# A change to a kernel

A Trainium2 kernel in Tile. Each change is traced through the code before it is run; then its result is given, and at the end why.

## The inputs

From the reference program:

~~~python
D_MODEL = 2048
BATCH = 1
SEQ = 512
DEPTH = 1
HEAD_DIM = 128
A_Q_HEADS = 8
A_KV_HEADS = 2
A_GROUP = A_Q_HEADS // A_KV_HEADS
WINDOW = 128
A_BLOCK = 128
B_HEADS = 8
GRID_W = 64
WIN_H = 8
WIN_W = 16
Q_COL_BLOCK = 16
K_COL_SPAN = Q_COL_BLOCK + WIN_W
D_FF = 5632
CONV_W = 3
ROPE_THETA = 10000.0
EPS = 1e-6
NEG = -1e30
A_Q_DIM = A_Q_HEADS * HEAD_DIM
A_KV_DIM = A_KV_HEADS * HEAD_DIM
B_DIM = B_HEADS * HEAD_DIM
IN_SPLITS = [A_Q_DIM, A_KV_DIM, A_KV_DIM, B_DIM, B_DIM, B_DIM, D_MODEL, D_MODEL]
IN_COLS = sum(IN_SPLITS)
kernel_name = "hybrid_window_gqa_natten_convglu"
_drawn_inputs = setup_inputs
def setup_inputs(seed: int = 0) -> dict:
    key = jax.random.key(seed)
    ks = jax.random.split(key, 20)
    f32 = jnp.float32
    def nrm(k, shape, scale):
        return jax.random.normal(k, shape, f32) * scale
    L = DEPTH
    return {
        "x": jax.random.normal(ks[0], (BATCH, SEQ, D_MODEL), f32),
        "norm_mix": 1.0 + nrm(ks[1], (L, D_MODEL), 0.02),
        "w_in": nrm(ks[2], (L, D_MODEL, IN_COLS), D_MODEL ** -0.5),
        "a_q_norm": 1.0 + nrm(ks[3], (L, HEAD_DIM), 0.02),
        "a_k_norm": 1.0 + nrm(ks[4], (L, HEAD_DIM), 0.02),
        "a_sink": nrm(ks[5], (L, A_Q_HEADS), 0.5),
        "b_q_norm": 1.0 + nrm(ks[6], (L, HEAD_DIM), 0.02),
        "b_k_norm": 1.0 + nrm(ks[7], (L, HEAD_DIM), 0.02),
        "b_rpb": nrm(ks[8], (L, B_HEADS, 2 * WIN_H - 1, 2 * WIN_W - 1), 0.1),
        "w_branch_a": nrm(ks[9], (L, A_Q_DIM, D_MODEL), A_Q_DIM ** -0.5),
        "w_branch_b": nrm(ks[10], (L, B_DIM, D_MODEL), B_DIM ** -0.5),
        "w_out": nrm(ks[11], (L, D_MODEL, D_MODEL), D_MODEL ** -0.5),
        "norm_ffn": 1.0 + nrm(ks[12], (L, D_MODEL), 0.02),
        "w_up": nrm(ks[13], (L, D_MODEL, 2 * D_FF), D_MODEL ** -0.5),
        "conv_w": nrm(ks[14], (L, CONV_W, 2 * D_FF), CONV_W ** -0.5),
        "conv_b": nrm(ks[15], (L, 2 * D_FF), 0.01),
        "w_down": nrm(ks[16], (L, D_FF, D_MODEL), D_FF ** -0.5),
    }
def setup_inputs(seed=0):
    import zlib
    import numpy as np
    out = dict(_drawn_inputs(seed))
    spreads = {}
    factors = {'norm_mix': 8.0,
     'a_q_norm': 8.0,
     'a_k_norm': 8.0,
     'a_sink': 8.0,
     'b_q_norm': 8.0,
     'b_k_norm': 8.0,
     'b_rpb': 6.726,
     'norm_ffn': 3.904,
     'conv_b': 7.769}
    for name, (base, spread) in spreads.items():
        noise = np.random.default_rng([zlib.crc32(name.encode()), seed]).standard_normal(out[name].shape)
        drawn = base * np.exp(spread * noise) if base else spread * noise
        out[name] = __import__('jax').numpy.asarray(drawn.astype(out[name].dtype))
    for name, factor in factors.items():
        out[name] = (out[name] * factor).astype(out[name].dtype)
    return out
~~~

## The kernel

This version passes the check below. Parts that the changes do not touch are left out, as marked.

~~~python
import math
from collections import deque
from contextlib import ExitStack
from functools import partial
import concourse.bass as bass
import concourse.tile as tile
from concourse import mybir
from concourse.masks import make_identity
from concourse._compat import with_exitstack
F32 = mybir.dt.float32
F32R = mybir.dt.float32r
AF = mybir.ActivationFunctionType
ALU = mybir.AluOpType
AX = mybir.AxisListType
PSUM = bass.MemoryType.PSUM
P = 128
D = 2048
S = 512
NT = S // P
KD = D // P
D_FF = 5632
HD = 128
EPS = 1e-6
ISQ = 1.0 / math.sqrt(HD)
KEPT = (("gffn", 16), ("conv_w", 264), ("conv_b", 88))
SMALLS = (("gqb", 1), ("gkb", 1), ("sink", 8), ("gqa", 128), ("gka", 128),
          ("cos", 256), ("sin", 256), ("mask_a", 384))
N_SLOTS, N_EXTRA, N_P, N_TR, N_QR, AHEAD = 56, 8, 8, 4, 7, 400
FILL, EDGE, WARM = 124, 120, 8
FIRST_HEAD, BETWEEN_HEADS, AHEAD_OF_ROWS = 24, 9.5, 5
READY = (2, 4, 6, 9, 12, 15, 16, 16)
LOADS = 1, 2, 3, 5, 6, 7, 8, 9
FORMS = 2, 0, 1, 4, 3, 6, 5
LAST_ORDER = 0, 5, 3, 4, 2, 6, 1
SPLITS_0 = {(0, 0): (3, 4), (0, 1): (5,), (0, 2): (6, 0), (0, 4): (1,), (0, 5): (2,),
            (1, 0): (3,), (1, 1): (4,), (1, 2): (5,), (1, 3): (6,)}
SPLITS = 3, 4, 5, 7, 8, 9, 10, 11
AHEAD_OF_SPLITS = 5, 6, 7, 9, 10, 11, 12
C_QA, C_KVA, C_QB, C_KB, C_VB, C_GA, C_GB = 0, 1024, 1536, 2560, 3584, 4608, 6656
# ... lines 40 to 46 left out
):
    nc = tc.nc
    pool = lambda name, bufs, **kw: ctx.enter_context(tc.tile_pool(name=name, bufs=bufs, **kw))
    const = pool("const", 1)
    small = pool("small", 4)
    fill = pool("fill", 1)
    big = pool("big", 1)
    pool("edge", 1, side="right").tile([P, EDGE], F32, tag="edge", name="edge")
    opened = {name: ExitStack() for name in ("inner", "loads", "rest")}
    def open_(stack, name, **kw):
        return opened[stack].enter_context(
            tc.tile_pool(name=name, bufs=1, reuse_waits="tile", **kw))
    ffn = {"a": pool("wa", 1), "b": open_("inner", "wb"), "q": open_("inner", "q1")}
    tmp = {"p": open_("inner", "tmp1"), "n": 3}
    ffn["f"], ffn["bufs"], ffn["width"] = open_("loads", "f1", side="right"), 4, 7
    ffn["ahead"], ffn["limit"] = 1, -1
    extra = open_("loads", "extra", side="right")
    att = {}
    first_banks = pool("pmm", 4, space=PSUM)
    more_banks = open_("inner", "pmm1", space=PSUM)
    banks = {"mm": deque([first_banks] * 4 + [more_banks] * 4)}
    def slot(dt=F32):
        return big.tile([P, S], dt, tag="s", name="s", bufs=N_SLOTS)
    def sums_slot(j):
        if j >= N_EXTRA // 4:
            return slot(F32R)
        return extra.tile([P, S], F32R, tag="e", name="e", bufs=N_EXTRA)
    def scratch():
        return tmp["p"].tile([P, S], F32, tag="t", name="t", bufs=tmp["n"])
    def bank(tag):
        banks[tag].rotate(-1)
        bufs = 4 if tag == "mm" else N_TR
        return banks[tag][-1].tile([P, S], F32, tag=tag, name=tag, bufs=bufs)
    def dma(dst, src):
        tc.keep_in_program_order(nc.sync.dma_start(dst, src))
    def mm(o, l, r, start, stop):
        return nc.tensor.matmul(
            o, l, r, start=start, stop=stop, skip_group_check=True).ins
    gmix = const.tile([P, KD], F32, tag="gmix", name="gmix")
    tc.keep_in_program_order(nc.scalar.dma_start(gmix, norm_mix))
    warm = const.tile([P, 1], F32, tag="warm", name="warm")
    nc.vector.memset(warm, 0.0)
    ident = const.tile([P, P], F32, tag="ident", name="ident")
    make_identity(nc, ident)
    mhalf = const.tile([P, 16], F32, tag="mhalf", name="mhalf")
    nc.gpsimd.memset(mhalf, -0.5)
    ones = const.tile([P, P], F32, tag="ones", name="ones")
    nc.gpsimd.memset(ones, 1.0)
    idle = bank("mm")
    for _ in range(WARM):
        nc.tensor.matmul(idle[:, :P], ones, ones, start=True, stop=True)
    nsink = const.tile([P, 8], F32, tag="nsink", name="nsink")
    n_kept = sum(width for _, width in KEPT)
    smalls = const.tile([P, n_kept], F32, tag="smalls", name="smalls")
    fill.tile([P, FILL], F32, tag="fill", name="fill")
    part = {}
    def parts_of(held, names):
        at = 0
        for name, width in names:
            part[name] = held[:, at:at + width]
            at += width
    parts_of(smalls, KEPT)
    gffn, cb = part["gffn"], part["conv_b"]
    cw = part["conv_w"].rearrange("p (f w) -> p f w", w=3)
    def load_masks():
        masks = att["rows"].tile([P, 1184], F32, tag="masks", name="masks")
        dma(masks[:, :small_in.shape[1] - n_kept], small_in[:, n_kept:])
        parts_of(masks, SMALLS)
        for name in ("cos", "sin"):
            part[name] = part[name].rearrange("p (t f) -> p t f", t=NT)
        nc.vector.tensor_scalar(nsink, part["sink"], -1.0, None, op0=ALU.mult)
        nc.vector.tensor_scalar(part["gqb"], part["gqb"], ISQ, None, op0=ALU.mult)
        nc.vector.tensor_scalar(part["gqa"], part["gqa"], -1.0, None, op0=ALU.mult)
    steps, units, queue = [], [], deque()
    at = {"load": 0, "sums": 0, "prep": 0, "use": 0}
    keep = tc.keep_in_program_order
    def step(layout, w, cols, acts, evac, k0=0, nk=KD, before=None, pre=None, post=None):
        steps.append(partial(run_step, layout, nk, acts, evac, before, pre, post))
        for k in range(k0, k0 + nk, 2):
            rows = w[k * P:(k + 2) * P]
            units.append(Tiles(
                [rows[:, c:c + n].rearrange("(b p) n -> p b n", p=P) for c, n in cols], len(units)))
    def ready(phase, d):
        while at[phase] < len(units) and at[phase] <= min(at["use"] + d, ffn["limit"]):
            at[phase] += 1
            yield units[at[phase] - 1]
    def load_units(d):
        for u in ready("load", d):
            u.load()
    def prep_to(n, hooks=((), (), ()), **kw):
        for i in range(at["prep"], min(n, ffn["limit"]) + 1):
            load_units(i - at["use"])
            units[i].prep(*hooks, **kw)
            hooks = (), (), ()
            at["prep"] += 1
        run_all(*hooks)
    def run_all(*hooks):
        for works in hooks:
            for work in works:
                work()
# ... lines 147 to 162 left out
    def next_unit():
        u = units[at["use"]]
        at["use"] += 1
        return u
    def run_queued(n):
        with tc.high_priority(offset=AHEAD):
            for _ in range(min(n, len(queue))):
                queue.popleft()()
    timeline, clock = [], {"slot": 0}
    def plan(slot, work, *args):
        timeline.append((slot, len(timeline), partial(work, *args)))
    def run_planned(until):
        timeline.sort()
        with tc.high_priority(offset=AHEAD):
            while timeline and timeline[0][0] <= until:
                timeline.pop(0)[2]()
    def behind_unit():
        return tc.issue_after(last["pe"])
    def run_step(layout, nk, acts, evac, before, pre, post):
        if pre:
            pre()
        kpb, outs = 2, 4
        ps = [bank("mm") for _ in range(outs)]
        def product(u, o, a, k, n=slice(0, S)):
            ah, al = acts[k]
            c = slice(o * P, (o + 1) * P)
            if layout == "f":
                lh, ll, rh, rl = u.hi[:, a, c], u.lo[:, a, c], ah[:, n], al[:, n]
            else:
                lh, ll, rh, rl = ah[:, c], al[:, c], u.hi[:, a, n], u.lo[:, a, n]
            mm(ps[o][:, n], lh, rh, k == n.start == 0, False)
            mm(ps[o][:, n], lh, rl, False, False)
            last["pe"] = mm(ps[o][:, n], ll, rh, False, k == nk - 1)
        for kb in range(nk // kpb):
            if before:
                before(kb)
            u = next_unit()
            advance()
# ... lines 201 to 205 left out
            for o in range(outs):
# ... lines 207 to 209 left out
                for a in range(kpb):
                    product(u, o, a, kb * kpb + a)
                if kb == nk // kpb - 1:
                    with tc.high_priority(offset=2 * AHEAD if timeline else 0):
                        evac(o, ps[o])
        if post:
            post()
    last = {}
    def split(src, alloc=slot, g=None):
        hi, lo = alloc(F32R), alloc(F32R)
        if g is None:
            nc.scalar.copy(hi, src)
            nc.vector.tensor_tensor(lo, src, hi.bitcast(F32), ALU.subtract)
        else:
            last["act"] = nc.scalar.activation(hi, src, AF.Copy, scale=g).ins
            last["dve"] = nc.vector.scalar_tensor_tensor(
                lo, src, g, hi.bitcast(F32), op0=ALU.mult, op1=ALU.subtract).ins
        return hi, lo
    def rs_from(ss, n, count, by, eps):
        nc.vector.tensor_scalar(ss, ss, by / count, eps, op0=ALU.mult, op1=ALU.add)
        nc.gpsimd.tensor_tensor(ss, ss, mhalf[:, :n], ALU.pow)
    def square_sum(name, k, src):
        if k == 0:
            sq = sums[name] = (
                slot() if name == "m" else tmp["p"].tile([P, S], F32, tag="sq", name="sq", bufs=1))
            nc.scalar.activation(sq, src, AF.Square)
        else:
            one = scratch()
            nc.scalar.activation(one, src, AF.Square)
            nc.vector.tensor_tensor(sums[name], sums[name], one, ALU.add)
    def row_factor(name):
        sq, b = sums[name], bank("tr" if "tr" in banks else "mm")
        for t in range(NT):
            with tc.issue_after(last["pe"]):
                nc.tensor.matmul(b[:, t:t + 1], sq[:, t * P:(t + 1) * P], ones[:, :1],
                                 start=True, stop=True)
        rs = const.tile([P, NT], F32, tag="rs" + name, name="rs")
        nc.vector.tensor_scalar(rs, b[:, :NT], 1.0 / D, EPS, op0=ALU.mult, op1=ALU.add)
        if name == "m":
            for by in (1, HD):
                rows["eps", by] = const.tile([P, NT], F32, tag=f"eps{by}", name="eps")
                nc.vector.tensor_scalar(rows["eps", by], rs, by * EPS, None, op0=ALU.mult)
        nc.gpsimd.tensor_tensor(rs, rs, mhalf[:, :NT], ALU.pow)
        def spread():
            diagonal = scratch()
            for t in range(NT):
                d = diagonal[:, t * P:(t + 1) * P]
                nc.vector.tensor_scalar(d, ident, rs[:, t:t + 1], None, op0=ALU.mult)
            with tc.issue_after(last["pe"]):
                nc.tensor.matmul(b, ones, diagonal, start=True, stop=True)
            row = const.tile([P, S], F32, tag="row", name="row")
            nc.scalar.copy(row, b)
            return rs, row
        return spread
    hT, h2T, rows, sums = [], [], {}, {}
    xt, squared, stage_ends = [], [], []
    def load_xT(n):
        for k in range(len(xt), len(xt) + n):
            xt.append(slot() if k < KD - 2 else scratch())
            dma(xt[k], x_t[k * P:(k + 1) * P])
    def first_loads():
        ffn["limit"] = stage_ends[0]
        load_xT(1)
        units[0].load(pieces=2)
        keep(nc.scalar.activation(warm, warm, AF.Square))
        at["load"] = 1
        split_first = lambda: hT.append(split(xt[0], g=gmix[:, :1]))
        prep_to(0, ((split_first,),), pieces=2)
        load_xT(1)
        prep_to(1)
        load_xT(4)
    def split_hT(kb):
        done = len(hT)
        for k in range(done, READY[kb]):
            hT.append(split(xt[k], g=gmix[:, k:k + 1]))
        load_xT(min(READY[min(kb + 3, 7)] , KD) - len(xt))
        if kb == 5:
            dma(smalls, small_in[:, :n_kept])
            ffn["ahead"] = 4
        with tc.issue_after(last["act"]), tc.issue_after(last["dve"]):
            for k in range(len(squared), done):
                squared.append(square_sum("m", k, xt[k]))
    def load_row(src, queue=nc.sync):
        raw = att["rows"].tile([P, 4, HD], F32, tag="qr", name="qr", bufs=N_QR)
        keep(queue.dma_start(raw.rearrange("p h d -> p (h d)"), src))
        return raw
    def head_square(raw, nh, t, sums, by, eps, whole):
        sq = scratch().rearrange("p (h d) -> p h d", d=HD)
        rs = sums[:, t, :nh]
        if whole:
            nc.scalar.activation(sq[:, :nh], raw[:, :nh], AF.Square)
            nc.vector.tensor_reduce(rs, sq[:, :nh], AX.X, ALU.add)
        for h in range(0 if whole else nh):
            nc.scalar.activation(sq[:, h], raw[:, h], AF.Square, accum_out=rs[:, h:h + 1])
        rs_from(rs, nh, HD, by, eps)
    def head_norm(raw, nh, t, sums):
        nc.vector.tensor_tensor(
            raw[:, :nh], raw[:, :nh],
            sums[:, t, :nh].unsqueeze(2).to_broadcast([P, nh, HD]), ALU.mult)
    def rotary(raw, nh, g, t):
        nc.vector.tensor_tensor(
            raw[:, :nh], raw[:, :nh], g.unsqueeze(1).to_broadcast([P, nh, HD]), ALU.mult)
        r4 = raw.rearrange("p h (two f) -> p h two f", two=2)[:, :nh]
        a = scratch().rearrange("p (h two f) -> p h two f", two=2, f=HD // 2)[:, :nh]
        b = scratch().rearrange("p (h two f) -> p h two f", two=2, f=HD // 2)[:, :nh]
        cs = part["cos"][:, t].unsqueeze(1).unsqueeze(1).to_broadcast([P, nh, 2, HD // 2])
        sn = part["sin"][:, t].unsqueeze(1).unsqueeze(1).to_broadcast([P, nh, 2, HD // 2])
        nc.vector.tensor_tensor(a, r4, cs, ALU.mult)
        nc.vector.tensor_tensor(b, r4, sn, ALU.mult)
        nc.vector.tensor_tensor(r4[:, :, 0], a[:, :, 0], b[:, :, 1], ALU.subtract)
        nc.vector.tensor_tensor(r4[:, :, 1], a[:, :, 1], b[:, :, 0], ALU.add)
    def heads_T(tiles, h, g=None, grid=False):
        b = bank("tr")
        bv = b.rearrange("p (c r) -> p r c", r=8)
        for t in range(NT):
            o = bv[:, 2 * t:2 * t + 2] if grid else b[:, t * P:(t + 1) * P]
            with behind_unit():
                nc.tensor.transpose(o, tiles[t][:, h], ident)
        return split(b, g=g)
    class Rows:
        def __init__(self, src, nh, first, every, g=None, on_row=None, scaled=False, queue=nc.sync):
            self.src, self.nh, self.g, self.on_row, self.scaled = src, nh, g, on_row, scaled
            self.queue = queue
            self.tiles, self.loaded = [None] * NT, [None] * NT
            self.sums = small.tile([P, NT, 4], F32, tag="rq", name="rq", bufs=5)
            for t in range(NT):
                plan(first + every * t - AHEAD_OF_ROWS, self.load, t)
                plan(first + every * t, self.work, t)
        def load(self, t):
            self.loaded[t] = load_row(self.src[:, t], self.queue)
        def work(self, t):
            raw, nh = self.loaded[t], self.nh
            if self.on_row:
                self.on_row(t, raw)
            by = HD if self.scaled else 1
            head_square(raw, nh, t, self.sums, by,
                        EPS if self.g is None else rows["eps", by][:, t:t + 1], self.g is None)
            if not self.scaled:
                head_norm(raw, nh, t, self.sums)
            if self.g is not None:
                rotary(raw, nh, part[self.g], t)
            self.tiles[t] = raw
    def split_rows(vh, vl, src, rs):
        nc.scalar.activation(vh, src, AF.Copy, scale=rs)
        nc.vector.scalar_tensor_tensor(
            vl, src, rs, vh.bitcast(F32), op0=ALU.mult, op1=ALU.subtract)
    dram = pool("dram", 1, space=bass.MemoryType.DRAM)
    out_a = [dram.tile([P, S], F32, name=f"out_a{h}") for h in range(8)]
    out_b = [dram.tile([P, S], F32, name=f"out_b{h}") for h in range(8)]
    raw_v = [dram.tile([S, S], F32, name=f"raw_v{i}") for i in range(2)]
    raw_rs = dram.tile([S, 1], F32, name="raw_rs")
    raw_a = [dram.tile([P, NT, S], F32, name=f"raw_a{i}") for i in range(3)]
    raw_b = [dram.tile([P, NT, S], F32, name=f"raw_b{p}") for p in range(4)]
    def project_v(half, **kw):
        by_row = raw_v[half].rearrange("(c r) n -> r c n", r=8)
        def evac(t, ps):
            if t % 2 == 0:
                held["v"] = quad("u")
            o = held["v"][:, t % 2]
            nc.scalar.copy(o, ps)
            for r in range(2):
                nc.gpsimd.dma_start(by_row[2 * t + r], o[64 * r:64 * r + 64])
        step("t", w_in, [(C_VB + half * S, S)], hT, evac, **kw)
    def by_chunks(rows):
        return rows[64:448].rearrange("(i p) n -> p i n", p=P), rows[448:], rows[:64]
    def load_chunks(dst, rows, queue):
        for o, x in zip((dst[:, 1:], dst[:64, 0], dst[64:, 0]), by_chunks(rows)):
            keep(queue.dma_start(o, x))
    def scale_of_chunks():
        rs = rows["rs"]
        for b in range(2):
            nc.gpsimd.dma_start(
                raw_rs.rearrange("(c t b) n -> b c (t n)", t=NT, b=2)[b], rs[64 * b:64 * b + 64])
        rows["rs_v"] = const.tile([P, 4, 1], F32, tag="rs_v", name="rs_v")
        load_chunks(rows["rs_v"], raw_rs, nc.gpsimd)
    def project_b(pair, **kw):
        def evac(t, ps):
            o = scratch()
            nc.scalar.activation(o, ps, AF.Copy, scale=rows["rs"][:, t:t + 1])
            nc.scalar.dma_start(raw_b[pair][:, t], o)
        step("t", w_in, [(C_QB + pair * 256, 256), (C_KB + pair * 256, 256)], hT, evac,
             **kw)
    def heads_b(pair):
# ... lines 393 to 395 left out
        def load_v():
            held_v.append(att["rows"].tile([P, 4, 256], F32, tag="v", name="v", bufs=1))
            c = pair % 2 * 256
            load_chunks(held_v[0], raw_v[pair // 2][:, c:c + 256], nc.gpsimd)
        def head_v(h):
            x = held_v[0][:, :, h * HD:(h + 1) * HD]
            nc.vector.tensor_tensor(
                x, x, rows["rs_v"].to_broadcast([P, 4, HD]), ALU.mult)
            hi, lo = v[h] = slot(F32R), slot(F32R)
            hi, lo = (o.rearrange("p (i d) -> p i d", d=HD) for o in (hi, lo))
            nc.scalar.copy(hi, x)
            nc.vector.tensor_tensor(lo, x, hi.bitcast(F32), ALU.subtract)
        plan(first - 19, load_v)
        def head(dst, i, h, g):
            dst[i] = heads_T(r.tiles, h, part[g], grid=True)
# ... lines 411 to 418 left out
        def row_v(t, raw):
            if t % 2 == 0:
                vh.append(slot(F32R))
                vl.append(slot(F32R))
            half = slice((t % 2) * 256, (t % 2) * 256 + 256)
            split_rows(vh[-1][:, half], vl[-1][:, half],
                       raw[:, 2:].rearrange("p h d -> p (h d)"), rows["rs"][:, t:t + 1])
        def head(r, dst, h):
            dst[h] = heads_T(r.tiles, h)
# ... lines 428 to 437 left out
    BANDS = tuple(
        (max(0, j - 1) * P, (min(4, j + 2) - max(0, j - 1)) * P, 0, S, 0) for j in range(4))
    WINDOWS = (0, 256, 0, 192, 64), (64, 256, 0, S, 0), (192, 256, 0, S, 0), (256, 256, 64, S, 0)
    BAND_CHUNKS = tuple(
        (max(0, i - 1), 1, [i * P - BANDS[j][0] for j in range(max(0, i - 1), min(4, i + 2))])
        for i in range(4))
    WINDOW_CHUNKS = (0, 3, (0, P)), (0, 1, (P, 0)), (1, 1, (P, 0)), (2, 1, (P, 0))
    BAND_GROUPS, WINDOW_GROUPS = ((0, 3), (1,), (2,)), ((0, 1), (2, 3))
    class Head:
        def __init__(self, dst, at, q, k, v_at, add_bias, spans, chunks, groups, sink=None, grid=False):
            self.dst, self.q, self.k, self.v_at, self.add_bias = dst, q, k, v_at, add_bias
            self.spans, self.chunks, self.groups = spans, chunks, groups
            self.sink, self.grid, self.p, self.live, self.b = sink, grid, [], [], {}
            for n in range(2):
                plan(at + 1.5 * n, self.scores, 2 * n)
            at += BETWEEN_HEADS + 0.75
            for n in range(len(groups)):
                plan(at + 2.5 * n, self.turn, n)
                plan(at + 2.5 * n + 4, self.values, n)
        def small(self, name):
            return small.tile([P, 4], F32, tag=name, name=name)
        def scores(self, first):
# ... lines 460 to 462 left out
            for j in (first, first + 1):
# ... lines 464 to 472 left out
                s = att["p"].tile([P, 384], F32, tag="p", name="p", bufs=N_P)
# ... lines 474 to 496 left out
        def turn(self, n):
# ... lines 498 to 505 left out
            ph, pl = (
                att["heads"].tile([P, S], F32R, tag=tag, name=tag, bufs=2) for tag in ("ph", "pl"))
# ... lines 508 to 510 left out
        def values(self, n):
# ... lines 512 to 527 left out
            res = att["heads"].tile([P, S], F32, tag="o", name="o", bufs=2)
# ... lines 529 to 534 left out
    def head_b(h, at, q, k, v, i):
        held_bias = {}
        def load_bias():
            held_bias["b"] = att["heads"].tile([P, 640], F32, tag="bias", name="bias", bufs=2)
            dma(held_bias["b"], bias_b[:, h * 640:(h + 1) * 640])
        def add_bias(j, k0, n, ps, s, least):
            off = (0, 192, 192, 448)[j]
            nc.vector.tensor_tensor_reduce(
                s, ps, held_bias["b"][:, off:off + n], scale=-1.0, scalar=3e38,
                op0=ALU.add, op1=ALU.min, accum_out=least)
# ... lines 545 to 548 left out
    def head_a(h, at, q, k, v, scale, i):
        g = h // 4
        def add_bias(j, k0, n, ps, s, least):
            off = k0 - j * P + P
            nc.vector.tensor_tensor_reduce(
                s, ps, part["mask_a"][:, off:off + n], scale=scale[:, j, i:i + 1],
                scalar=nsink[:, h:h + 1], op0=ALU.add, op1=ALU.min, accum_out=least)
        def v_at(kt):
            c = (kt % 2) * 256 + g * P
            return v[0][kt // 2][:, c:c + P], v[1][kt // 2][:, c:c + P]
        Head(out_a[h], at, lambda: q[i], lambda: k[g], v_at, add_bias,
             BANDS, BAND_CHUNKS, BAND_GROUPS, sink=h)
    early, under_way, windows = deque(), deque(), []
    class Product:
        def __init__(self, w, first, kept, turn):
            self.w, self.first, self.turn = w, first, turn
            self.kept = dram.tile([P, 4, 256], F32, name=f"sums{first}") if kept else None
            self.made = self.ahead = False
        def load(self):
            self.ahead = self.made
            f = self.f = load_tile()
            dma(f[:, 0:2], self.w[:, 1])
            if self.ahead:
                dma(f[:, 2], self.w[:, 0, 0])
                dma(f[:, 3:], self.kept)
            else:
                dma(f[:, 2:4], self.w[:, 0])
        def sums(self):
            if self.ahead:
                return []
            f = self.f
            add = lambda *args: keep(nc.vector.tensor_tensor(*args, ALU.add))
            return [
                lambda: add(f[:, 4:2:-1], f[:, 1:3],
                            f[:, 3].unsqueeze(1).to_broadcast([P, 2, 256])),
                lambda: add(f[:, 6], f[:, 3], f[:, 1]),
                lambda: add(f[:, 5], f[:, 6], f[:, 0])]
        def sums_ahead(self):
            k, (a, b) = self.kept, (self.w[:, i] for i in range(2))
            twice = lambda v: v.unsqueeze(1).to_broadcast([P, 2, 256])
            add = partial(nc.gpsimd.dma_start, accum_op=ALU.add)
            yield nc.gpsimd.dma_start(k[:, 0:2], a)
            yield add(k[:, 0:2], self.w[:, :, 1])
            yield nc.gpsimd.dma_start(k[:, 2:4], twice(k[:, 0]))
            yield add(k[:, 2:4], twice(b[:, 1]))
            yield add(k[:, 2], b[:, 0])
            self.made = True
        def prep_alone(self):
            run_all(carried)
            carried.clear()
            ffn["limit"] -= 1
            self.parts = [None] * 7
            for f in LAST_ORDER:
                src, o = self.f[:, FORMS[f]], slot(F32R)
                keep(nc.scalar.copy(o[:, :256], src))
                keep(nc.vector.tensor_tensor(
                    o[:, 256:], src, o[:, :256].bitcast(F32), ALU.subtract))
                self.parts[f] = o[:, :256], o[:, 256:]
        def prep(self, *hooks):
            forms = []
            for b, (tag, n) in enumerate((("a", 4), ("b", 3))):
                run_all(hooks[b])
                at = 28 if self.turn and b else 16
                hi, lo = (
                    ffn[tag].tile(
# ... lines 614 to 623 left out
    def load_tile():
        return ffn["f"].tile(
            [P, ffn["width"], 256], F32, tag="f", name="f", bufs=ffn["bufs"])
    def make_early():
        u = at["use"]
        for begun, steps_ahead in [*under_way]:
            if (u - begun) % 2:
                continue
            step_ahead = next(steps_ahead, None)
            if step_ahead is None:
                under_way.remove((begun, steps_ahead))
            else:
                keep(step_ahead)
        if early and any(a <= u < b and (u - a) % n == 0 for a, b, n in windows):
            under_way.append((u, early.popleft().sums_ahead()))
    def quad(tag):
        return ffn["q"].tile([P, 2, S], F32, tag=tag, name=tag, bufs=2)
    def form_sums(src):
        y = src.rearrange("p j (t n) -> p (j t) n", t=2)
        one, two = (scratch().rearrange("p (t n) -> p t n", t=2) for _ in range(2))
        t = one[:, 0], one[:, 1], two[:, 0], two[:, 1]
        keep(nc.vector.tensor_tensor(
            one, y[:, 3::-3], y[:, 1].unsqueeze(1).to_broadcast([P, 2, 256]), ALU.subtract))
        keep(nc.vector.tensor_tensor(t[2], t[0], y[:, 0], ALU.add))
        keep(nc.vector.tensor_tensor(t[3], t[2], y[:, 2], ALU.subtract))
        return y, one, two
    def forms(src):
        y, one, two = form_sums(src)
        all_ = y[:, 0], y[:, 2], two[:, 1], one[:, 1], one[:, 0], two[:, 0], y[:, 3]
        res = [slot(F32R) for _ in all_]
        for i in (0, 1, 6, 4, 3, 5, 2):
            v, o = all_[i], res[i]
            nc.scalar.copy(o[:, :256], v)
            nc.vector.tensor_tensor(o[:, 256:], v, o[:, :256].bitcast(F32), ALU.subtract)
        return [(o[:, :256], o[:, 256:]) for o in res]
    def products(w, pairs, acts, evac, before=None, after=None, kept=(), total=None, layout="f", final=None):
        n, ps = len(pairs), []
        def product(u, i, f, ms=range(2)):
            (wh, wl), (ah, al) = u.parts[f], acts[i][f]
            for m in ms:
                o, s = ps[f][:, m * 256:(m + 1) * 256], slice(m * P, (m + 1) * P)
                lh, ll, rh, rl = (
                    (wh[:, s], wl[:, s], ah, al) if layout == "f" else
                    (ah[:, s], al[:, s], wh, wl))
                mm(o, lh, rh, i == m == 0, False)
                mm(o, lh, rl, False, False)
                last["pe"] = mm(o, ll, rh, False, i == n - 1 and m == 1)
# ... lines 671 to 699 left out
    class Tiles:
        at = 0, 32
        def __init__(self, w, first):
            self.w, self.first = w, first
        def load(self, pieces=1):
            self.f = load_tile()[:, :4]
            view, c = self.f.rearrange("p (b c) n -> p b (c n)", b=2), 0
            for w in self.w:
                n = w.shape[-1]
                if pieces == 1:
                    dma(view[:, :, c:c + n], w)
                else:
                    for queue, b, d, e in (
                            (nc.sync, 0, 0, 256), (nc.scalar, 0, 256, 512), (nc.sync, 1, 0, 512)):
                        keep(queue.dma_start(view[:, b, d:e], w[:, b, d:e]))
                c += n
        def sums(self):
            return []
        def prep(self, *hooks, pieces=1):
            hi, lo = (
                ffn["a"].tile(
# ... lines 721 to 735 left out
        at = 16, 16
    def tiles_by_halves(w, pairs, acts, evac, before=None, after=None):
# ... lines 738 to 763 left out
    def combine(ps, evac, total=None):
# ... lines 765 to 768 left out
        add = lambda *args: keep(nc.vector.tensor_tensor(*args))
        four = low[:, :, right] if total is None else v()
        def one():
            keep(nc.scalar.copy(p1, q1))
            add(top[:, :, left], q2, p1, ALU.add)
            keep(nc.scalar.copy(four, q5))
            if total is None:
                keep(nc.scalar.copy(low[:, :, left], q4))
            else:
                a, b = total
                add(low[:, :, left], q4, b[:, :, left], ALU.subtract)
                add(top[:, :, left], top[:, :, left], a[:, :, left], ALU.add)
                add(low[:, :, right], four, b[:, :, right], ALU.subtract)
                add(four, four, a[:, :, right], ALU.add)
        def two():
            add(v2, p1, q6, ALU.subtract)
            add(p1, v2, four, ALU.add)
            add(top[:, :, right], q3, p1, ALU.add)
            if total is not None:
                evac(0, top)
            keep(nc.vector.scalar_tensor_tensor(
                v2, q7, -1.0, v2, op0=ALU.mult, op1=ALU.subtract))
        def three():
            both = low.rearrange("p m (t n) -> p m t n", t=2)
            for m in (slice(0, 2),) if total is None else (slice(0, 1), slice(1, 2)):
                add(both[:, m], v2[:, m].unsqueeze(2).to_broadcast([P, m.stop - m.start, 2, 256]),
                    both[:, m], ALU.subtract)
            evac(top, low) if total is None else evac(1, low)
        return one, two, three
    def combine_last(ps, total, store):
# ... lines 799 to 802 left out
        (tl, tr), (ll, lr), (al, ar), (bl, br) = (
            (t[:, :, left], t[:, :, right]) for t in (top, low, *total))
        op = lambda *args: keep(nc.vector.tensor_tensor(*args))
        keep(nc.scalar.copy(p1, q1))
        op(tl, q1, al, ALU.add)
        op(v2, p1, q6, ALU.subtract)
        op(p1, v2, q5, ALU.add)
        op(lr, q5, br, ALU.subtract)
        op(tr, p1, ar, ALU.add)
        keep(nc.vector.scalar_tensor_tensor(
            v2, q7, -1.0, v2, op0=ALU.mult, op1=ALU.subtract))
        op(lr, v2, lr, ALU.subtract)
        op(ll, q4, bl, ALU.subtract)
        op(ll, v2, ll, ALU.subtract)
        store(1, low, slice(0, 512))
        op(tr, tr, q3, ALU.add)
        store(0, top, right)
        for m in range(2):
            op(tl[:, m], tl[:, m], q2[:, m], ALU.add)
            store(0, top, left, (m,))
    def begin_rows():
        opened["loads"].close()
        ffn["f"], ffn["bufs"], ffn["width"] = open_("rest", "f2", side="right"), 3, 4
        ffn["ahead"], ffn["limit"] = 3, stage_ends[1]
        att["tmp"] = open_("rest", "tmp2", side="right")
        att["rows"] = open_("rest", "rows", side="right")
        load_masks()
        prep_to(at["use"] + 1)
# ... lines 831 to 836 left out
    def begin_attention():
        opened["inner"].close()
        del ffn["q"], ffn["b"]
        tmp["p"], tmp["n"] = att["tmp"], 4
        att["heads"] = open_("rest", "heads", side="right")
        att["p"] = open_("rest", "p", side="right")
        banks["mm"] = deque([first_banks])
        banks["tr"] = deque([open_("rest", "ptr", space=PSUM)])
    def end_attention():
        run_planned(math.inf)
        opened["rest"].close()
        again = lambda name, **kw: ctx.enter_context(
            tc.tile_pool(name=name, bufs=1, reuse_waits="tile", **kw))
        ffn["f"], ffn["bufs"], ffn["width"] = again("f3", side="right"), 4, 7
        ffn["ahead"], ffn["limit"] = 4, len(units) - 1
        ffn["q"] = again("q3", side="right")
        ffn["b"] = again("wb3")
        tmp["p"], tmp["n"] = again("tmp3", side="right"), 3
        del banks["tr"]
        banks["mm"] = deque([first_banks] * 4 + [again("pmm3", space=PSUM)] * 4)
        load_units(2)
    ra, merged, oa, ob, hf, held = {}, [None] * KD, [], [], {}, {}
    gate_a, gate_b = (
        [dram.tile([P, 2, S], F32, name=f"gate_{n}{j}") for j in range(KD // 2)] for n in "ab")
    def before_gates(kb):
        if kb == 1:
            rows["m"] = row_factor("m")
        if kb == 3:
            rows["rs"], rows["m"] = rows["m"]()
            scale_of_chunks()
        form_h(kb)
    def form_h(j):
        a, b = xt[2 * j], xt[2 * j + 1]
        for i, x in enumerate((a, b)):
            keep(nc.scalar.activation(x, x, AF.Copy, scale=gmix[:, 2 * j + i:2 * j + i + 1]))
        left, right = slice(0, 256), slice(256, 512)
        add = lambda *args: keep(nc.vector.tensor_tensor(*args))
        add(b[:, right], b[:, right], a[:, right], ALU.subtract)
        add(a[:, right], a[:, left], a[:, right], ALU.subtract)
        add(a[:, left], a[:, left], b[:, right], ALU.add)
        add(b[:, left], a[:, left], b[:, left], ALU.subtract)
        highs, lows = ((sums_slot(j), sums_slot(j)) for _ in range(2))
        for hi, lo, x in zip(highs, lows, (a, b)):
            keep(nc.scalar.copy(hi, x))
            add(lo, x, hi.bitcast(F32), ALU.subtract)
        half = lambda k, c: (hT[2 * j + k][0][:, c], hT[2 * j + k][1][:, c])
        both = lambda i, c: (highs[i][:, c], lows[i][:, c])
        hf[j] = ([half(0, left), half(1, left), both(1, left), both(0, right),
                   both(1, right), both(0, left), half(1, right)])
    def load_parts(src):
        hi, lo = slot(F32R), slot(F32R)
        dma(lo.bitcast(F32), src)
        return hi, lo
    def split_parts(hi, lo):
        raw = lo.bitcast(F32)
        nc.scalar.copy(hi, raw)
        nc.vector.tensor_tensor(lo, raw, hi.bitcast(F32), ALU.subtract)
    def gate_products(blk, **kw):
        dst, c = (gate_a, gate_b)[blk // 4], C_GA + blk * 512
        def evac(*halves):
            def row_factor_on(u):
                keep(nc.vector.tensor_tensor(
                    u, u, rows["m"].unsqueeze(1).to_broadcast([P, 2, S]), ALU.mult))
            def store():
                for i, u in enumerate(halves):
                    keep(nc.scalar.activation(u, u, AF.Sigmoid))
                    nc.gpsimd.dma_start(dst[2 * (blk % 4) + i], u)
            queue.extend((wait, wait, partial(row_factor_on, halves[0]),
                          partial(row_factor_on, halves[1]), store))
        products(columns(c), range(KD // 2), hf, evac, **kw)
    def columns(c):
        return w_in[:, c:c + 512].rearrange("(d b p) (h n) -> d p b h n", b=2, p=P, h=2)
    def row_products(i, c, **kw):
        def evac(*halves):
            for h, u in enumerate(halves):
                dst = raw_a[i][:, :, h * 256:(h + 1) * 256].rearrange("p (t m) n -> p m t n", m=2)
                src = u.rearrange("p m (t n) -> p m t n", t=2)
                for m in range(2):
                    nc.gpsimd.dma_start(dst[:, m], src[:, m])
        products(columns(c), range(KD // 2), hf, evac, layout="t", **kw)
    def parts_behind(src, dst, first):
        def before(kb):
            n = 2 * (kb - first)
            if 0 <= n < 8:
                dst.extend(load_parts(o) for o in src[n:n + 2])
            for parts in dst[max(0, n - 2):max(0, n)]:
                split_parts(*parts)
        return before
    def branch_a(blk):
        def before(kb):
            if kb == 1:
                for m in range(4 * blk, 4 * blk + 4):
                    ra[m] = slot()
                    nc.gpsimd.dma_start(ra[m], gate_a[m // 2][:, m % 2])
            if blk == 3 and kb == 2:
                end_attention()
            if blk == 3:
                parts_behind(out_b, ob, 0)(kb)
        def evac(o, ps):
            m = 4 * blk + o
            nc.vector.tensor_tensor(ra[m], ps, ra[m], ALU.mult)
        step("f", w_branch_a, [(blk * 512, 512)], oa, evac, nk=8, before=before)
    def branch_b(blk):
        def before(kb):
            if blk == 0:
                parts_behind(out_b, ob, 0)(kb + 4)
            if kb == 1:
                for j in range(2):
                    held[j] = quad("a")
                    nc.gpsimd.dma_start(held[j], gate_b[2 * blk + j])
        def evac(o, ps):
            m = 4 * blk + o
            s, r = held[o // 2][:, o % 2], ra[m]
            nc.vector.tensor_tensor(s, ps, s, ALU.mult)
            nc.vector.tensor_tensor(r, r, s, ALU.add)
            merged[m] = split(r)
        step("f", w_branch_b, [(blk * 512, 512)], ob, evac, nk=8, before=before)
    project_v(0, pre=first_loads, before=split_hT)
    project_v(1, before=before_gates)
# ... lines 956 to 958 left out
        row_products(i, c, after=(
            lambda u: begin_rows() if u == 7 else None) if i == 2 else None)
# ... lines 961 to 972 left out
    total = [dram.tile([P, 2, S], F32, name=f"total{j}") for j in range(KD // 2)]
    def scale_pair(j):
        scaled[j] = quad("a")
        for i in range(2):
            m = 2 * j + i
            nc.scalar.activation(scaled[j][:, i], x2[m], AF.Copy, scale=gffn[:, m:m + 1])
    def form_pair(j):
        if j not in scaled:
            scale_pair(j)
        h2[j] = forms(scaled.pop(j))
    def project_out(n):
        def pre():
            for m in range(4 * n, 4 * n + 4):
                x2[m] = slot()
                dma(x2[m], x_t[m * P:(m + 1) * P])
        def before(kb):
            if n == 1 and kb in (2, 5):
                form_pair(0 if kb == 2 else 1)
            if n == 2 and kb == 3:
                scale_pair(2)
                scale_pair(3)
            if n == 3 and kb in (2, 4, 6):
                form_pair({2: 2, 4: 3, 6: 4}[kb])
        def evac(o, ps):
            m = 4 * n + o
            nc.vector.tensor_tensor(x2[m], ps, x2[m], ALU.add)
            nc.gpsimd.dma_start(total[m // 2][:, m % 2], x2[m])
            square_sum("f", m, x2[m])
# ... lines 1001 to 1004 left out
    act = [dram.tile([P, 8, 256], F32, name=f"act{j}") for j in range(pairs_ff)]
    def scale(u):
        keep(nc.vector.tensor_tensor(
            u, u, rows["f"].unsqueeze(1).to_broadcast([P, 2, S]), ALU.mult))
    class Conv:
        def __init__(self, u, idx):
            self.u, self.idx = u, idx
        def middle(self):
            u, self.o, first = self.u, quad("o"), quad("a")
            for m in range(2):
                i = self.idx + m
                keep(nc.scalar.activation(
                    self.o[:, m], u[:, m], AF.Identity, bias=cb[:, i:i + 1], scale=cw[:, i, 1:2]))
                keep(nc.scalar.activation(first[:, m], u[:, m], AF.Copy, scale=cw[:, i, 0:1]))
            keep(nc.gpsimd.dma_start(
                self.o[:, :, 1:], first[:, :, :S - 1], accum_op=ALU.add))
        def last(self):
            third = quad("a")
            for m in range(2):
                keep(nc.scalar.activation(
                    third[:, m], self.u[:, m], AF.Copy, scale=cw[:, self.idx + m, 2:3]))
            keep(nc.gpsimd.dma_start(
                self.o[:, :, :S - 1], third[:, :, 1:], accum_op=ALU.add))
    parts = [range(7), range(7, 14), range(14, pairs_ff)]
# ... lines 1029 to 1031 left out
    FORM_OF = 0, 7, 1, 6, 4, 3, 5, 2
    VALUES, SUMS = (0, 2), (4, 6)
    def load_act(part, n, blocks=None):
        if 0 <= n < len(parts[part]):
            if n == len(acts[part]):
                acts[part].append(([None] * 8, deque()))
            for b in blocks or (2, 4, 6, 0):
                o = slot(F32R)
                c = slice(0, 512) if b or not part else slice(256, 512)
                dma(o[:, c].bitcast(F32), act[parts[part][n]][:, b:b + (c.stop - c.start) // 256])
                acts[part][n][1].append((b, o, c))
    def split_act(part, n, count=4):
        if 0 <= n < len(parts[part]):
            forms, raws = acts[part][n]
            for _ in range(count):
                b, lo, c = raws.popleft()
                if c.start:
                    hi = lo[:, :256]
                else:
                    hi = slot(F32R)
                keep(nc.scalar.copy(hi, lo[:, c].bitcast(F32)))
                keep(nc.vector.tensor_tensor(
                    lo[:, c], lo[:, c].bitcast(F32), hi.bitcast(F32), ALU.subtract))
                for j in range((c.stop - c.start) // 256):
                    forms[FORM_OF[b + j]] = (
                        hi[:, j * 256:(j + 1) * 256], lo[:, c.start + j * 256:c.start + (j + 1) * 256])
    def up(s):
        def evac(gate, val):
            g, v = Conv(gate, 2 * s), Conv(val, 44 + 2 * s)
            made = []
            def silu():
                keep(nc.scalar.activation(g.o, g.o, AF.Silu))
            def out_part():
                keep(nc.vector.tensor_tensor(v.o, g.o, v.o, ALU.mult))
                made.extend(form_sums(v.o))
                keep(nc.gpsimd.dma_start(act[s][:, :4], made[0]))
            def store():
                for o, x in ((4, made[1]), (6, made[2])):
                    keep(nc.gpsimd.dma_start(act[s][:, o:o + x.shape[1]], x))
            one, two, three = (unfinished.popleft() for _ in range(3))
            queue.extend((
                wait, lambda: (one(), scale(gate)), two,
                lambda: (three(), g.middle(), scale(val)), v.middle, wait, g.last, v.last))
            unfinished.extend((silu, out_part, store))
        def before(i):
            if s == 0 and i in (0, 2, 4):
                form_pair(5 + i // 2)
            if s == 0 and i == 4:
                rows["f"] = row_factor("f")
            if s == 0 and i == 7:
                rows["f"] = rows["f"]()[1]
            if s == pairs_ff - 1:
                load_act(0, i - 1, VALUES)
                split_act(0, i - 5, 2)
        view = w_up.rearrange("(d b p) (h n) -> d p b h n", b=2, p=P, h=2)
        products(view[:, :, :, :, s * 256:(s + 1) * 256], range(KD // 2), h2, evac,
                 before=before,
                 kept={0: range(8), pairs_ff - 1: (2, 4, 5)}.get(s, (2,)))
    def down(n, *run):
        part, pairs, held = run[0], [j for p in run for j in parts[p]], []
        class forms_at:
            def __getitem__(self, i):
                k = len(parts[part])
                return acts[run[i // k]][i % k][0] if len(run) > 1 and i < k else (
                    acts[run[-1]][i - (len(pairs) - len(parts[run[-1]]))][0])
        def before(i):
            if n == part == 0:
                load_act(0, i, SUMS)
            elif len(run) > 1 and i in LOADS:
                load_act(run[1], LOADS.index(i))
            if part == 0 and n == 1 and i == 1:
                queue.extend(unfinished)
            if run[-1] == 2 and i == len(pairs) - 4:
                for j in range(2):
                    held.append(quad("ao"[j]))
                    dma(held[j], total[2 * n + j])
        def after(i):
            if part == 0 and (n, i) in SPLITS_0:
                for j in SPLITS_0[n, i]:
                    split_act(0, j, 2)
            elif len(run) > 1 and i in SPLITS:
                split_act(run[1], SPLITS.index(i))
        def evac(*results):
            for j, r in enumerate(results):
                nc.gpsimd.dma_start(total[2 * n + j], r, accum_op=ALU.add)
        def evac_total(j, r, c=slice(0, 512), ms=range(2)):
            for m in ms:
                queue = (nc.sync, nc.scalar)[m] if n == 3 else nc.gpsimd
                row = (4 * n + 2 * j + m) * P
                queue.dma_start(out[row:row + P, c], r[:, m, c])
        def evac_plain(ps):
            res = quad("u"), quad("u")
            for m in range(4):
                keep(nc.scalar.copy(res[m // 2][:, m % 2], ps[m]))
            evac(*res)
        if part == n == 0:
# ... lines 1128 to 1141 left out
def kernel(**inputs):
# ... lines 1143 to 1156 left out
    def col_mask(j, k0, n):
        qc = 16 * j + np.arange(P)[:, None] // 8
        kc = k0 + np.arange(n)[None, :]
        cs = np.clip(qc - 8, 0, 48)
        return (kc >= cs) & (kc < cs + 16)
# ... lines 1162 to 1190 left out
    args = [nc.dram_tensor(n, v.shape, mybir.dt.from_np(v.dtype), kind="ExternalInput").ap()
            for n, v in arrays.items()]
    args.append(nc.dram_tensor("out_x", (D, S), F32, kind="ExternalOutput").ap())
# ... lines 1194 to 1198 left out
~~~

## The check

Each version is built for the chip and then run in the instruction-level simulator with its race detector on. The run must end, and the outputs must be finite and agree with the reference within bounds. A version can fail by a data race, a semaphore race, a deadlock, NaN or inf, wrong values, a read of memory that it has not written, or a refusal by the build. The simulator fills memory that was never written with NaN and refuses most reads of bytes that still belong to an earlier tile. Tile gives a tile its slot at its first write; tiles of one tag take their slots in the order in which the code first writes them, while other ready work may be reordered; a deadlock over slots is found when the kernel is built.

## Change 1, to the kernel above

~~~diff
--- before.py
+++ after.py
@@ -90,8 +90,11 @@
     make_identity(nc, ident)
     mhalf = const.tile([P, 16], F32, tag="mhalf", name="mhalf")
     nc.gpsimd.memset(mhalf, -0.5)
-    ones = const.tile([P, P], F32, tag="ones", name="ones")
-    nc.gpsimd.memset(ones, 1.0)
+    ones_r = const.tile([P, P], F32R, tag="ones", name="ones")
+    plain_ones = scratch()[:, :P]
+    nc.gpsimd.memset(plain_ones, 1.0)
+    nc.gpsimd.tensor_copy(ones_r, plain_ones)
+    ones = ones_r.bitcast(F32)
     idle = bank("mm")
     for _ in range(WARM):
         nc.tensor.matmul(idle[:, :P], ones, ones, start=True, stop=True)
@@ -238,29 +241,34 @@
             nc.scalar.activation(one, src, AF.Square)
             nc.vector.tensor_tensor(sums[name], sums[name], one, ALU.add)
     def row_factor(name):
-        sq, b = sums[name], bank("tr" if "tr" in banks else "mm")
+        sq = sums[name]
+        u = ffn["q"].tile([P, 2, S], F32R, tag="u", name="u", bufs=2)
+        hi, lo = u[:, 0], u[:, 1]
+        nc.scalar.copy(hi, sq)
+        nc.vector.tensor_tensor(lo, sq, hi.bitcast(F32), ALU.subtract)
+        def spread():
+            b = bank("mm")
+            with tc.issue_after(last["pe"]):
+                mm(b, ones_r, hi, True, False)
+                mm(b, ones_r, lo, False, True)
+            row = const.tile([P, S], F32, tag="row", name="row")
+            nc.vector.tensor_scalar(row, b, 1.0 / D, EPS, op0=ALU.mult, op1=ALU.add)
+            nc.gpsimd.tensor_tensor(row, row, mhalf[:, :1].to_broadcast([P, S]), ALU.pow)
+            return row
+        return spread
+    def scale_of_rows(name):
+        b = bank("mm")
         for t in range(NT):
             with tc.issue_after(last["pe"]):
-                nc.tensor.matmul(b[:, t:t + 1], sq[:, t * P:(t + 1) * P], ones[:, :1],
+                nc.tensor.matmul(b[:, t:t + 1], sums[name][:, t * P:(t + 1) * P], ones[:, :1],
                                  start=True, stop=True)
         rs = const.tile([P, NT], F32, tag="rs" + name, name="rs")
         nc.vector.tensor_scalar(rs, b[:, :NT], 1.0 / D, EPS, op0=ALU.mult, op1=ALU.add)
-        if name == "m":
-            for by in (1, HD):
-                rows["eps", by] = const.tile([P, NT], F32, tag=f"eps{by}", name="eps")
-                nc.vector.tensor_scalar(rows["eps", by], rs, by * EPS, None, op0=ALU.mult)
+        for by in (1, HD):
+            rows["eps", by] = const.tile([P, NT], F32, tag=f"eps{by}", name="eps")
+            nc.vector.tensor_scalar(rows["eps", by], rs, by * EPS, None, op0=ALU.mult)
         nc.gpsimd.tensor_tensor(rs, rs, mhalf[:, :NT], ALU.pow)
-        def spread():
-            diagonal = scratch()
-            for t in range(NT):
-                d = diagonal[:, t * P:(t + 1) * P]
-                nc.vector.tensor_scalar(d, ident, rs[:, t:t + 1], None, op0=ALU.mult)
-            with tc.issue_after(last["pe"]):
-                nc.tensor.matmul(b, ones, diagonal, start=True, stop=True)
-            row = const.tile([P, S], F32, tag="row", name="row")
-            nc.scalar.copy(row, b)
-            return rs, row
-        return spread
+        return rs
     hT, h2T, rows, sums = [], [], {}, {}
     xt, squared, stage_ends = [], [], []
     def load_xT(n):
@@ -860,9 +868,11 @@
         [dram.tile([P, 2, S], F32, name=f"gate_{n}{j}") for j in range(KD // 2)] for n in "ab")
     def before_gates(kb):
         if kb == 1:
+            rows["rs"] = scale_of_rows("m")
+        if kb == 2:
             rows["m"] = row_factor("m")
-        if kb == 3:
-            rows["rs"], rows["m"] = rows["m"]()
+        if kb == 4:
+            rows["m"] = rows["m"]()
             scale_of_chunks()
         form_h(kb)
     def form_h(j):
@@ -1079,7 +1089,7 @@
             if s == 0 and i == 4:
                 rows["f"] = row_factor("f")
             if s == 0 and i == 7:
-                rows["f"] = rows["f"]()[1]
+                rows["f"] = rows["f"]()
             if s == pairs_ff - 1:
                 load_act(0, i - 1, VALUES)
                 split_act(0, i - 5, 2)
~~~

### Trace

1. The hunks in order.
- Hunk 1: `ones` becomes `ones_r`, F32R in `const`, filled by `nc.gpsimd.tensor_copy` from `plain_ones`, a `scratch()` tile (tag "t", 3 bufs). `ones` is now its F32 bitcast.
- Hunk 2: `row_factor` takes a `[P, 2, S]` F32R tile of tag "u" (bufs 2) and splits the sum of squares. Its `spread` takes a `bank("mm")`, runs two matmuls and writes `row` with a Pool pow. `scale_of_rows` keeps the four N=1 matmuls, `rs` and the eps tiles.
- Hunk 3: `before_gates` calls at kb 1, 2 and 4.
- Hunk 4: `rows["f"]()` loses its `[1]`.

2. Ones. `tmp["p"]`, `scratch` and the pools exist before this point. The memset writes columns 0..127 and the copy reads exactly those. Could this scratch slot starve "t"? Its last reader is the copy. `xt[14]`, `xt[15]` and the squares' `one` come later and can take the slot. The value 1.0 is exact under any F32R rounding, so the F32 view still reads 1.0. Both Pool operands are in SBUF. Each Q7 core copies the partitions it wrote itself, and Tile adds the waits. `ones_r` is produced as F32R, the dtype its new matmuls use. The `ones[:, :1]` slice stays valid.

3. Arithmetic. The matmul gives `lhsT.T @ rhs`: b[m, n] = sum over p of (hi + lo)[p, n]. That is the sum of squares of token n, the same on all 128 partitions. The squares over k = 0..15 were already added into `sums[name]`, so partitions times k covers D = 2048. Then `1.0 / D`, `EPS` and pow -0.5 give the old row's value. The old path spread `rs` through a diagonal and the new one computes it in place. hi + lo keeps nearly fp32 precision. Closed.

4. Operands. hi and lo are `[P, 512]`, and the output is 512 fp32, one 2 KiB bank. The first matmul has start=True and the second start=False, so the second adds where the bits are set. The open groups of project_v(1) sit in other banks, and the Trainium skill's PSUM page limits the clearing to the written bank. The DVE `tensor_scalar` reads one PSUM input. The Pool pow reads `row` and `mhalf[:, :1].to_broadcast([P, S])`, both SBUF. Column 0 of `mhalf` is set by its memset.

5. Completeness of the sum for "m". At kb = 7 of project_v(0), `done = len(hT)` is `READY[6]` = 16, so `squared` reaches 16 before project_v(1) begins. `scale_of_rows` at kb 1 and `row_factor` at kb 2 read the finished sum. For "f", `square_sum("f", 15, ...)` runs in project_out(3)'s evac, before up(0) reaches i = 4.

6. Slots of `big`. `sums["m"]` holds one of 56 slots and is now read until kb 2 rather than kb 1. Live count: hT 32, xt 14, sum 1, total 47. form_h(0) and form_h(1) use `extra` and free four: 43. From j = 2 each takes four and, up to j = 6, frees two. If the sum stayed live, j = 6 would peak at 55 and j = 7 at 32 + 1 + 24 = 57. The sum's last reads are the split at kb 2, traced before form_h(2), and they wait on nothing from form_h. Its slot is free by then and the peak is 56. Closed.

7. Tag "u" for "m". First writes in order: project_v(0) t = 0, t = 2, the new tile at kb 2, then project_v(1) t = 0, t = 2. The new tile takes the first slot once four `nc.gpsimd.dma_start(by_row...)` finish, and these depend on earlier work only. project_v(1) t = 0 reuses the second, and t = 2 reuses the new tile's slot, whose last readers are the matmuls at kb 4, ahead of the evacuations at kb 7. Does anything between kb 2 and kb 4 take "u"? `form_h` and `scale_of_chunks` do not. No cycle. F32 and F32R have equal size, 4096 bytes per partition, so the tag does not grow.

8. Tag "u" for "f". Held from i = 4 to i = 7 of up(0). `ffn["q"]` was reopened in `end_attention`. form_pair uses "a" and scratch, and project_out uses slots. The lines that allocate combine's `top` and `low` are left out; up(0)'s own results can only be combined after its last product at i = 7, by which time the matmuls that free the tile are traced. The printed `before` and `evac` show no other "u" in the gap.

9. Banks for "m". Numbering the allocations: idle 1; project_v(0) 2..5; project_v(1) 6..9; scale_of_rows 10; spread 11, one more than before. The deque is four of each pool with 4 bufs each, so allocation n comes from the same pool as n - 8. Number 10 reuses 2 and 11 reuses 3, both evacuated in project_v(0). The first seven-bank product takes 12..18, where 17 reuses 10, read by one DVE op. Then 18 reuses 11, read by `tensor_scalar`.

10. Does the shift of one matter when `opened["inner"].close()` drops `more_banks`? With three row products and eight gate products as the four-block `gate_a`/`gate_b` layout suggests, the next step formerly started at 88 (mod 8 = 0) and now at 89 (mod 8 = 1). The old phase was not specially aligned, so the code does not visibly rely on it. The call sites are left out; the remainder is uncertain.

11. Banks for "f". Formerly one bank was taken at i = 4, now one at i = 7. The product holds seven and this is the eighth; its predecessor eight back is project_out(3)'s last bank, already evacuated. The count is unchanged afterwards.

12. Names and order. `rows["rs"]` is set at kb 1 and `scale_of_chunks` reads it at kb 4. `rows["m"]` is a function at kb 2 and the row at kb 4, while `row_factor_on` reads it only in later gates. The eps tiles are written from `rs` before pow. `row` is one slot shared by "m" and "f", as before, and gate reads end long before up(0). Nothing printed reads an "f" `rs`. `last["pe"]` is set before each `issue_after`. The removed `diagonal` only lowers scratch demand.

13. No fault follows from the printed lines. The riskiest new access is the "u" tile held across two calls; its release by the matmuls in `spread`, called at kb 4 and i = 7 ahead of the next "u" writer, closes it. The forecast is a pass, with doubt left for the bank phase and the hidden combine lines.

Verdict before the run: it passes the check (chance of passing: 82 in 100).

### Result

The version passed the check.

## Why change 1 passed

A near version deadlocked:

~~~text
DeadlockException: Deadlock detected!
Tile t_786 (needed by I-788, InstTensorCopy from kernel.py::245) is waiting for a slot of tag 't' (without tag= or offset=, a tile's tag is its name) of pool 'tmp1' (bufs=3); all of that tag's slots are held by t_394, t_444, t_785.
Tile f_852 (needed by I-853, InstDMACopy from kernel.py::83) is waiting for a slot of tag 'f' (without tag= or offset=, a tile's tag is its name) of pool 'f1' (bufs=4); all of that tag's slots are held by f_641, f_703, f_759, f_808.
If the tiles on a line above must be live at the same time, raise bufs= for their tag or give some of them another tag.
[cut]
~~~

From that version to this one:

~~~diff
--- before.py
+++ after.py
@@ -74,6 +74,4 @@
     def scratch():
         return tmp["p"].tile([P, S], F32, tag="t", name="t", bufs=tmp["n"])
-    def scratch_r():
-        return tmp["p"].tile([P, S], F32R, tag="t", name="t", bufs=tmp["n"])
     def bank(tag):
         banks[tag].rotate(-1)
@@ -93,6 +91,9 @@
     mhalf = const.tile([P, 16], F32, tag="mhalf", name="mhalf")
     nc.gpsimd.memset(mhalf, -0.5)
-    ones = const.tile([P, P], F32, tag="ones", name="ones")
-    nc.gpsimd.memset(ones, 1.0)
+    ones_r = const.tile([P, P], F32R, tag="ones", name="ones")
+    plain_ones = scratch()[:, :P]
+    nc.gpsimd.memset(plain_ones, 1.0)
+    nc.gpsimd.tensor_copy(ones_r, plain_ones)
+    ones = ones_r.bitcast(F32)
     idle = bank("mm")
     for _ in range(WARM):
@@ -241,13 +242,14 @@
             nc.vector.tensor_tensor(sums[name], sums[name], one, ALU.add)
     def row_factor(name):
-        sq, hi, one = sums[name], scratch_r(), scratch_r()[:, :P]
+        sq = sums[name]
+        u = ffn["q"].tile([P, 2, S], F32R, tag="u", name="u", bufs=2)
+        hi, lo = u[:, 0], u[:, 1]
         nc.scalar.copy(hi, sq)
-        nc.scalar.copy(one, ones)
-        nc.vector.tensor_tensor(sq.bitcast(F32R), sq, hi.bitcast(F32), ALU.subtract)
+        nc.vector.tensor_tensor(lo, sq, hi.bitcast(F32), ALU.subtract)
         def spread():
             b = bank("mm")
             with tc.issue_after(last["pe"]):
-                mm(b, one, hi, True, False)
-                mm(b, one, sq.bitcast(F32R), False, True)
+                mm(b, ones_r, hi, True, False)
+                mm(b, ones_r, lo, False, True)
             row = const.tile([P, S], F32, tag="row", name="row")
             nc.vector.tensor_scalar(row, b, 1.0 / D, EPS, op0=ALU.mult, op1=ALU.add)
~~~

The place most easily broken is tag "t" of pool `tmp1`, with 3 bufs. `load_xT` puts `xt[14]` and `xt[15]` in `scratch()` (`slot() if k < KD - 2 else scratch()`), and `form_h(7)` reads them last. So one slot is free through kb 2 to kb 4 of `project_v(1)`.

The near version took two there, `scratch_r(), scratch_r()[:, :P]`, both needed until `spread` at kb 4. The message fits: counted from the hunk header, its line 245 is `nc.scalar.copy(one, ones)`, so `t_786` is `one` and `t_785`, taken just before it, is `hi`; `t_394` and `t_444` are likely the two `xt` tiles. Their release in `form_h(7)` comes behind the blocked copy, and the full tag "f" is the same stall seen from the loads.

Here `hi` and `lo` are halves of one `ffn["q"].tile(... tag="u", bufs=2)`, and `ones_r` lives in `const`, so `row_factor` takes no "t" slot. Its `plain_ones` scratch has its last reader, the copy, traced before the `xt` tiles are first written. The "u" tile gets its slot from earlier stores and gives it back at the matmuls in `spread`, before `project_v(1)` evacuates at kb 7.

The original kernel stood because its `spread` took one scratch tile, `diagonal`. The deciding rule, that a tile waits while all slots of its tag are held, is in the message; the counts come from the code.

The trace in hindsight. The forecast was right. Step 7 decided it, with step 12 for scratch: the "u" tile waits only on earlier stores and is freed before the next "u" writer. Recounted: 56 slots at the peak, 57 had the sum stayed live; 10 and 11 for the two banks, where the original took 10 alone. Step 12 never counted the held "t" slots, two of three, which is the margin the near version overran. Steps 8 and 10 rested on left-out lines, step 10 on a guessed number of products; the pass settles both doubts for the build and the simulator. A chip was not run.

To carry over. When a temporary is held across several calls of a step, count the slots of its tag already held by tiles that are read last in a later call, here `xt[14]` and `xt[15]`, before placing it there.
